# A change to a kernel

A Trainium2 kernel in raw Bass. Each change is traced through the code before it is run; then its result is given, and at the end why.

## The inputs

From the reference program:

~~~python
D_MODEL = 1024
BATCH = 1
SEQ = 256
DEPTH = 2
SSM_WIDTH = D_MODEL // 2
SSM_GROUP = 16
SSM_GROUPS = SSM_WIDTH // SSM_GROUP
SSM_STATE = 64
ATTN_WIDTH = D_MODEL - SSM_WIDTH
ATTN_HEAD_DIM = 64
ATTN_HEADS = ATTN_WIDTH // (2 * ATTN_HEAD_DIM)
IN_COLS = SSM_WIDTH + 3 * ATTN_WIDTH
D_FF = 2752
N_EXPERTS = 8
TOP_K = 2
D_FF_EXPERT = 3584
N_DENSE = (DEPTH + 1) // 2
N_MOE = DEPTH // 2
Q_BLOCK = 128
NORM_EPS = 1e-6
STEP_MIN = 1e-3
STEP_MAX = 1e-1
kernel_name = "hymba_style_s5_diffattn_moe_encoder"
~~~

The reference program's inputs, by name, type and shape:

~~~text
x: float32 [1, 256, 1024]
g_mix: float32 [2, 1024]
w_in: float32 [2, 1024, 2048]
ssm_lambda_re: float32 [2, 2, 32, 64]
ssm_lambda_im: float32 [2, 2, 32, 64]
ssm_log_step: float32 [2, 2, 32]
ssm_b_re: float32 [2, 2, 32, 64, 16]
ssm_b_im: float32 [2, 2, 32, 64, 16]
ssm_c_re: float32 [2, 2, 32, 16, 64]
ssm_c_im: float32 [2, 2, 32, 16, 64]
ssm_d: float32 [2, 512]
w_glu: float32 [2, 512, 512]
b_glu: float32 [2, 512]
g_ssm_out: float32 [2, 512]
lambda_q1: float32 [2, 64]
lambda_k1: float32 [2, 64]
lambda_q2: float32 [2, 64]
lambda_k2: float32 [2, 64]
g_subln: float32 [2, 128]
w_out: float32 [2, 1024, 1024]
g_ffn: float32 [2, 1024]
dense_w_gate: float32 [1, 1024, 2752]
dense_w_up: float32 [1, 1024, 2752]
dense_w_down: float32 [1, 2752, 1024]
w_router: float32 [1, 1024, 8]
b_router: float32 [1, 8]
moe_w_gate: float32 [1, 8, 1024, 3584]
moe_w_up: float32 [1, 8, 1024, 3584]
moe_w_down: float32 [1, 8, 3584, 1024]
g_final: float32 [1024]
~~~

## The kernel

This version passes the check below. Parts that the changes do not touch are left out, as marked.

~~~python
import math
from contextlib import ExitStack
import numpy as np
import concourse.bass as bass
from concourse import mybir
ALU = mybir.AluOpType
ACT = mybir.ActivationFunctionType
F32 = mybir.dt.float32
F32R = mybir.dt.float32r
I32 = mybir.dt.int32
U32 = mybir.dt.uint32
AX = mybir.AxisListType
P = 128
D = 1024
KT = D // P
SEQ = 256
TT = SEQ // P
DEPTH = 2
SW = 512
FT = SW // P
GROUP, STATE = 16, 64
NG = SW // GROUP
GP = NG // 2
ST = GP * 2
PAIRS = GP // 2
NCH = SEQ // 2
# ... lines 27 to 56 left out
STEPS = max(GP + 3, ATN_AT[-1] + 3)
def beside(i):
    work = []
    for k, at in enumerate(ZQKV_AT):
        if at == i:
            work.append((f"zqkv{k}", "A"))
            if k == 0:
                work += [(f"loc{d}", "D") for d in range(2)]
    for h in range(HEADS):
        at = i - HEAD_AT[h]
# ... lines 67 to 153 left out
    at, turn, filled = {}, {}, [0] * (PLACES + ONCE)
# ... lines 155 to 164 left out
before = {}
PLACED, LANDED = placed()
def encoder(nc, x, consts, rows, params, bmat, cmat, dmat, wmix, wglu, wrouter, wdense, wmoe, tokens, out):
    with ExitStack() as ctx:
# ... lines 169 to 173 left out
        ps = ctx.enter_context(nc.psum_tensor("ps", [P, 8, 512], F32))
# ... lines 175 to 185 left out
        hT = sb("hT", [P, KT, SEQ])
# ... lines 187 to 196 left out
        exact = sb("exact", [P, P + TT * SEQ], F32R)
# ... lines 198 to 224 left out
        sb("hidden_and_picks", [P, 2 * 2 * SEQ + 2 * HC + 2 * TT * CAP])
        slots = sb("slots", [P, 2, SEQ], F32R)
# ... lines 227 to 231 left out
        xh = sb("xh", [P, KT, SEQ], F32R)
        xl = sb("xl", [P, KT, SEQ], F32R)
        hidh = sb("hidh", [P, 2, SEQ], F32R)
        hidl = sb("hidl", [P, 2, SEQ], F32R)
        hv = sb("hv", [P, 2, HC])
        pick = sb("pick", [P, 2, TT, CAP])
        wT = sb("wT", [P, 2, SEQ])
# ... lines 239 to 253 left out
        bw = sb("bw", [P, PAIRS, 2, 2, P])
        cw = sb("cw", [P, 2, ST, 64])
        loc = sb("loc", [P, PAIRS, P])
        phase = sb("phase", [P, 2, SEQ])
        turns = sb("turns", [P, 2, 2, SEQ])
        trig = sb("trig", [P, 3, 3, SEQ])
        ush = sb("ush", [P, PAIRS, NCH + 1])
        usw = sb("usw", [P, PAIRS, NCH])
        small = sb("small", [P, 20, ST])
        fold = sb("fold", [P, 2, 2 * ST])
        v = sb("v", [P, TT, 512])
        uT = sb("uT", [P, FT, SEQ])
        yq = uT
        qk = sb("qk", [P, 2, HEADS, SEQ])
        cyt = sb("cyt", [P, KT + 2 * FT, SEQ])
        half = [hT[:, 4 * k:4 * k + 4].rearrange("p f t -> p (f t)") for k in range(2)]
        lent = raw[:, PLACE[LENT[0]]:PLACE[LENT[-1]] + 1].rearrange("p b n -> p (b n)")
        outs = [ybuf[:], half[0]]
        def part(at, *shape):
            names = "abcd"[:len(shape)]
            sizes = dict(zip(names, shape))
            flat = lent[:, at * SEQ:at * SEQ + math.prod(shape) * SEQ]
            return flat.rearrange(f"p ({' '.join(names)} t) -> p {' '.join(names)} t", **sizes)
        ri2 = part(0, 2)
        st = part(2, 3, 2)
        ro = part(8, 2, 2, 2)
        S = hn[:].rearrange("p h (m q t) -> p h m q t", m=2, q=TT)
        AT = hT[:, 0:2]
        diag = hT[:, 2:4].rearrange("p m (q t) -> p m q t", q=TT)
        osq = hT[:, 4:8].rearrange("p (k a) t -> p k a t", k=2)
        ctmp = lent.rearrange("p (r i n) -> p r i n", r=2, n=32)
        btmp = lent[:, 0:8 * SEQ].rearrange("p (r d k a h) -> p r d k a h", r=2, d=2, k=PAIRS, a=2)
        qT, kT = qk[:, 0], qk[:, 1]
        wg = qk[:].rearrange("p a (f b) t -> p (a f) (b t)", b=2)
        cat, yt, th = cyt[:, 0:KT], cyt[:, KT:KT + FT], cyt[:, KT + FT:KT + 2 * FT]
        bt = cyt[:].rearrange("p (k r) (d m) -> p k r d m", k=PAIRS, d=2)
        bth = cyt[:].rearrange("p (k r) (d a j h) -> p k r d a j h", k=PAIRS, d=2, a=2, j=2)
        ident = cst[:, C_ID:C_ID + P]
        ones = cst[:, C_ONE:C_ONE + P]
        identr, distr = exact[:, 0:P], exact[:, P:P + TT * SEQ]
        names = """in_x0 in_x1 in_cst in_par in_b in_c in_glu in_wr out_done unit_done emptied_act emptied_dve act_chain
            dve_chain sumsq rstd hn_ready small_act small_dve cw_ready phase_ready frac_ready trig_ready bu_ready
            bu_read bu_turned ri_ready scanned summed c_done gin gtanh g_ready gss_done gss_root qs_ready
            score_ready sums_ready diag_ready normed cat_ready hi_done lo_done piece_done silu_done
            hv_ready turned hid_hi hid_lo dense_added lg_done routed_exp ex_done gain_in sel_ready pos_done
            tagged rows_tagged tables_ready order_ready final_ready products in_d u_zero in_ush in_usw lamb_ready in_yq in_yq_last in_id
            fsumsq frstd xh_part xl_part scale_ready dense_half hn_out in_tokens in_exact
            final_gain final_sum final_mean final_root final_inverse
            picked meta_done meta_out in_rows in_light_rows gathered xh_half xl_half xlight_done
            slots_ready acc_act acc_dve scattered added
            light_done light_silu lv_ready light_turned light_hid light_half light_act light_dve
            in_hn o_picked o_gathered o_xh o_xl o_weighed o_turned o_ready o_half o_act o_dve o_scattered o_added""".split()
        s = {n: sem(n) for n in names}
        mix_full = [sem(f"mix_full{i}") for i in range(2)]
        raw_full = [sem(f"raw_full{i}") for i in range(RING)]
        ring_full = [sem(f"ring_full{i}") for i in range(PLACES + ONCE)]
        block = ctx.enter_context(nc.Block())
        def chunk(l, k):
            return 6 * l + k
        def last_use(c):
            return unit(c // 6, "zu", 1) if c % 6 == 0 else unit(c // 6, f"zqkv{2 * (c % 6) - 1}")
        def mix_wait(eng, c):
            eng.wait_ge(mix_full[c % 2], 16 * (c // 2 + 1))
        class Stack:
            def __init__(self, m):
                self.moe, self.n = m is not None, NC_D if m is None else NC_E
                self.shift = 0 if self.moe else SKIP
                self.m = 0 if m is None else m
                main = (3 * NC_D + SKIP) // RING - HEAVY * (3 * NC_E // RING)
                self.q0, self.c0, self.k0 = (3 * NC_D, NC_D, main) if self.moe else (0, 0, 0)
            def slot(self, j):
                return (j + self.shift) % RING
            def piece(self, j, g):
                return self.m * (3 * NC_E) + g * RING + (self.q0 + j)
            def chunk(self, c, g):
                return self.m * NC_E + g * 2 + (self.c0 + c)
            def loads(self, j, g):
                turns = self.m * (3 * NC_E // RING) + g + (self.k0 + (j + self.shift) // RING)
                return turns * 16 + (0 if self.slot(j) < SKIP else 16)
            def walk(self, eng, step):
                order = [("A", 0), ("B", 0)]
                for c in range(1, self.n):
                    order += [("A", c), ("B", c), ("D", c - 1)]
                order.append(("D", self.n - 1))
                turns = (self.n - 1) // 2
                for j in range(8):
                    step(j, 0, *order[j])
                peeled = 0 if self.moe else 1
                with eng.Fori(1, turns - peeled) as g:
                    for j in range(2, 8):
                        step(j, g, *order[j])
                for j in range(2, 8) if peeled else ():
# ... lines 346 to 351 stand in the diff
            return slice(e, e + 1) if isinstance(e, int) else bass.ds(e, 1)
        def at_least(eng, what, n):
            if not isinstance(n, int) or n > 0:
                eng.wait_ge(s[what], n)
        @block.sync
        def _(sp):
            sp.dma_start(X[:, 0], x[:, 0]).then_inc(s["in_x0"], 16)
            sp.dma_start(cst[:, 0:C_ONE], consts[:, 0:C_ONE]).then_inc(s["in_id"], 16)
            sp.dma_start(X[:, 1], x[:, 1]).then_inc(s["in_x1"], 16)
            sp.dma_start(par[:], params).then_inc(s["in_par"], 16)
            def mix(l, k):
                c = chunk(l, k)
                if k >= 2:
                    sp.wait_ge(s["unit_done"], last_use(c - 2) + 1)
                elif l:
                    sp.wait_ge(s["piece_done"], 3 * NC_D - RING + k + 1)
                sp.dma_start(mixw[:, c % 2], wmix[l, k]).then_inc(mix_full[c % 2], 16)
            def glu(l):
                sp.wait_ge(s["unit_done"], unit(l, f"map{HEADS - 1}.1") + 1)
                sp.dma_start(wg, wglu[l]).then_inc(s["in_glu"], 16)
            def spread_u(l):
                sp.wait_ge(s["u_zero"], l + 1)
                sp.wait_ge(s["emptied_act"], emptied(unit(l, "zu", 1))[1])
                for q in range(4):
                    for j in range(2):
                        to = 64 * (q % 2) + 32 * j
                        sp.dma_start(ush[to:to + 32, q // 2:PAIRS:2, j:j + NCH],
                                     uT[32 * q:32 * q + 32, :, j * NCH:(j + 1) * NCH]).then_inc(s["in_ush"], 16)
                for q in range(4):
                    for j in range(2):
                        to = 64 * (q % 2) + 32 * (1 - j)
                        sp.dma_start(usw[to:to + 32, q // 2:PAIRS:2, :],
                                     uT[32 * q:32 * q + 32, :, j * NCH:(j + 1) * NCH]).then_inc(s["in_usw"], 16)
            def gather_y(l, ft):
                sp.wait_ge(s["g_ready"], FT * l + ft + 1)
                if ft == 0:
                    sp.wait_ge(s["in_ush"], 128 * (l + 1))
                    sp.wait_ge(s["in_usw"], 128 * (l + 1))
                for b in range(2):
                    for a in range(2):
                        for j in range(2):
                            at, to = 64 * a + 32 * j, 32 * (2 * b + a)
                            sp.dma_start(yq[to:to + 32, ft, j * NCH:(j + 1) * NCH],
                                         th[at:at + 32, ft, b * NCH:(b + 1) * NCH]).then_inc(s["in_yq_last" if ft == FT - 1 else "in_yq"], 16)
            def mixer(l):
# ... lines 397 to 403 left out
                sp.dma_start(cw[:], cmat[l]).then_inc(s["in_c"], 16)
                sp.dma_start(loc[:], dmat[l]).then_inc(s["in_d"], 16)
# ... lines 406 to 416 left out
                for ft in range(1, FT - 1):
                    gather_y(l, ft)
                sp.wait_ge(s["c_done"], GP * (l + 1))
# ... lines 420 to 426 left out
                gather_y(l, FT - 1)
# ... lines 428 to 520 left out
        def _(pool):
            pool.dma_start(identr, consts[:, C_ID:C_ID + P]).then_inc(s["in_exact"], 16)
            pool.dma_start(distr, consts[:, C_DIST:C_DIST + TT * SEQ]).then_inc(s["in_exact"], 16)
            for l in range(DEPTH):
                for i in range(GP):
                    n = GP * l + i
                    b = i % 2
                    pool.wait_ge(s["scanned"], n + 1)
                    if n >= 2:
                        pool.wait_ge(s["c_done"], n - 1)
                    nc.gpsimd.tensor_tensor(ro[:, b, 0], st[:, n % 3], trig[:, n % 3, 0:1, :].to_broadcast([P, 2, SEQ]),
# ... lines 532 to 535 left out
                    nc.gpsimd.tensor_tensor(ro[:, b, 0], ro[:, b, 0], ro[:, b, 1],
                                            ALU.add).then_inc(s["summed"], 1)
# ... lines 538 to 555 left out
        def _(act):
            chain = [0]
            def link(ins):
                chain[0] += 1
                ins.then_inc(s["act_chain"], 1)
                act.wait_ge(s["act_chain"], chain[0])
# ... lines 562 to 589 left out
            def phases(l, i):
                n = GP * l + i
# ... lines 592 to 594 left out
                for d in range(2):
                    turn = small[:, 4, 2 * i + d:2 * i + d + 1]
                    c = slice(d * NCH, (d + 1) * NCH)
                    nc.scalar.activation(phase[:, 0, c], cst[:, C_T:C_T + NCH], ACT.Copy, scale=turn)
                    ins = nc.scalar.activation(phase[:, 1, c], cst[:, C_T:C_T + NCH], ACT.Identity, bias=col[:, 17:18],
# ... lines 600 to 602 left out
            def nearest(l, i):
                act.wait_ge(s["act_chain"], chain[0])
                if GP * l + i >= 2:
                    act.wait_ge(s["trig_ready"], GP * l + i - 1)
                nc.scalar.activation(turns[:, i % 2], phase[:], ACT.Copy, bias=ROUND).then_inc(s["phase_ready"], 1)
            def trigs(l, i, between=None):
                n = GP * l + i
# ... lines 610 to 618 left out
            def gelu_tanh(l, ft):
                act.wait_ge(s["gin"], FT * l + ft + 1)
                nc.scalar.activation(th[:, ft], th[:, ft], ACT.Tanh, scale=GELU_C).then_inc(s["gtanh"], 1)
            def attention(l, h, at):
                if at == T_EXP:
                    if h >= 2:
                        full(unit(l, f"turn{h - 2}"))
                    for m in range(2):
                        act.wait_ge(s["score_ready"], 2 * (HEADS * l + h) + m + 1)
                        pb = ps[:, bank(unit(l, f"map{h}.{m}"))]
                        for q in range(TT):
                            c = 4 * (h % 2) + 2 * m + q
                            ins = nc.scalar.activation(S[:, h % 2, m, q], pb[:, q * SEQ:(q + 1) * SEQ], ACT.Exp,
# ... lines 632 to 648 left out
                elif at == T_OUT:
                    u = unit(l, f"head{h}")
                    full(u)
                    nc.scalar.activation(cat[:, FT + h], ps[:, bank(u), 0:SEQ], ACT.Copy, scale=col[:, 15:16])
                    nc.scalar.activation(osq[:, h // 2, h % 2], ps[:, bank(u), 0:SEQ],
# ... lines 654 to 694 left out
            for l in range(DEPTH):
# ... lines 696 to 716 left out
                for k in range(PAIRS):
                    u = unit(l, "bt", k)
                    full(u)
                    nc.scalar.activation(bw[:, k], ps[:, bank(u)].rearrange("p (r d m) -> p r d m", r=2, d=2),
# ... lines 721 to 723 left out
                for i in range(STEPS):
                    if i + 2 < GP:
                        phases(l, i + 2)
                        trigs(l, i + 1, lambda: nearest(l, i + 2))
                    elif i + 1 < GP:
                        trigs(l, i + 1)
                    for k in range(6):
# ... lines 731 to 735 left out
                        if k < 4:
                            h = 2 * (k % 2)
                            if k < 2:
                                for a in range(2):
                                    ins = nc.scalar.activation(qT[:, h + a], pb[:, a * SEQ:(a + 1) * SEQ], ACT.Copy,
# ... lines 741 to 756 left out
                    if i % 4 == 1 and 1 < i < GP + 2:
                        gelu_tanh(l, i // 4 - 1)
                stack = Stack(None)
                act.wait_ge(s["c_done"], GP * (l + 1))
# ... lines 761 to 766 left out
                for k in range(2):
                    u = unit(l, "glu", k)
                    full(u)
                    for j in range(2):
                        f = 2 * k + j
                        ins = nc.scalar.activation(th[:, f], ps[:, GLU_BANKS[k], j * 256:j * 256 + 256], ACT.Tanh,
                                                   bias=col[:, 20 + f:21 + f], scale=0.25)
                    ins.then_inc(s["emptied_act"], 1)
                act.wait_ge(s["gss_done"], l + 1)
                nc.scalar.activation(col[:, 32:34], ps[:, 2, 0:TT], ACT.Sqrt, bias=col[:, 19:20],
                                     scale=1.0 / SW).then_inc(s["gss_root"], 1)
# ... lines 778 to 885 left out
            def over_expert(n):
                def middle():
                    act.wait_ge(s["o_turned"], n)
                    nc.scalar.activation(wT[:, 0], ps[:, 7, 0:SEQ], ACT.Copy).then_inc(s["o_ready"], 1)
# ... lines 890 to 923 left out
        def _(dve):
            chain = [0]
            def link(ins):
                chain[0] += 1
                ins.then_inc(s["dve_chain"], 1)
                dve.wait_ge(s["dve_chain"], chain[0])
            def full(u):
                dve.wait_ge(s["unit_done"], u + 1)
            ts, tt, stt = nc.vector.tensor_scalar, nc.vector.tensor_tensor, nc.vector.scalar_tensor_tensor
# ... lines 933 to 961 left out
            def wrap(dst, src, tmp):
                link(ts(tmp, src, ROUND, None, ALU.add))
                link(stt(dst, tmp, ROUND, src, ALU.subtract, ALU.subtract))
            def scalars(l):
# ... lines 966 to 980 left out
                stt(sm[:, 8], sm[:, 9], ROUND, sm[:, 10], ALU.subtract, ALU.subtract).then_inc(s["small_dve"], 1)
# ... lines 982 to 1029 left out
                for d in range(2):
                    tt(b(0, d), b(0, d), btmp[:, 1, d], ALU.subtract)
                    ins = tt(b(1, d), b(1, d), btmp[:, 0, d], ALU.add)
                ins.then_inc(s["lamb_ready"], 1)
            def fold_c(l):
                def f(k):
                    return fold[:, k].rearrange("p (t a) -> p t a", a=1).to_broadcast([P, 2 * ST, 32])
                c = [cw[:, r].rearrange("p i (j n) -> p (i j) n", j=2) for r in range(2)]
                dve.wait_ge(s["lamb_ready"], l + 1)
                dve.wait_ge(s["in_c"], 16 * (l + 1))
                tt(ctmp[:, 0], c[0], f(1), ALU.mult)
                link(tt(ctmp[:, 1], c[1], f(1), ALU.mult))
                tt(c[0], c[0], f(0), ALU.mult)
                link(tt(c[1], c[1], f(0), ALU.mult))
                tt(c[0], c[0], ctmp[:, 1], ALU.subtract)
                stt(c[1], c[1], -1.0, ctmp[:, 0], ALU.mult, ALU.subtract).then_inc(s["cw_ready"], 1)
                dve.wait_ge(s["cw_ready"], l + 1)
            def local(l):
                dve.wait_ge(s["in_d"], 16 * (l + 1))
                for d in range(2):
                    u = unit(l, f"loc{d}")
                    full(u)
                    for a in range(2):
                        at, to = 64 * a + 32 * d, 64 * a + 32 * (1 - d)
                        blk = loc[at:at + 32, :, to:to + 32]
                        got = ps[at:at + 32, bank(u)].rearrange("p (k a n) -> p k a n", a=2, n=32)[:, :, a, :]
                        ins = tt(blk, blk, got, ALU.add)
                    ins.then_inc(s["emptied_dve"], 1)
            def fracs(l, i):
                n = GP * l + i
                dve.wait_ge(s["phase_ready"], n + 1)
                stt(turns[:, i % 2], turns[:, i % 2], ROUND, phase[:], ALU.subtract,
# ... lines 1062 to 1090 stand in the diff
                dve.wait_ge(s["ri_ready"], n + 1)
                if n >= 3:
                    dve.wait_ge(s["products"], n - 2)
                for d in range(2):
                    decay = small[:, 16, 2 * i + d:2 * i + d + 1].to_broadcast([P, NCH])
# ... lines 1096 to 1102 stand in the diff
                full(u)
                c, least = 64 + 4 * (h % 2) + 2 * m, col[:, 34 + 2 * m:36 + 2 * m]
                at_least(dve, "score_ready", 2 * (HEADS * l + h) + m - 1)
                link(nc.vector.tensor_reduce(least, ps[:, bank(u)].rearrange("p (a t) -> p a t", a=TT), axis=AX.X, op=ALU.min))
                ts(col[:, c:c + 2], least, SLOPES[h], None, ALU.mult).then_inc(s["score_ready"], 1)
            def sums(l, h):
                c = 4 * (h % 2)
                dve.wait_ge(s["emptied_act"], emptied(unit(l, f"map{h}.1"))[1])
                link(nc.vector.reciprocal(col[:, 80 + c:84 + c], col[:, 72 + c:76 + c]))
                ts(col[:, 82 + c:84 + c], col[:, 82 + c:84 + c], col[:, 14:15], None, ALU.mult).then_inc(s["sums_ready"], 1)
            def head_norm(l, b):
                dve.wait_ge(s["emptied_act"], emptied(unit(l, f"oms{b}"))[1])
                heads = cat[:, FT + 2 * b:FT + 2 * b + 2]
                link(nc.vector.reciprocal(osq[:, b], osq[:, b]))
                tt(heads, heads, osq[:, b], ALU.mult).then_inc(s["normed"], 1)
            def attention_out(l, b, at):
                for k in range(2 * at, 2 * at + 2):
                    u = unit(l, f"atn{b}.{k}")
                    full(u)
                    if b:
                        dve.wait_ge(s["emptied_dve"], emptied(unit(l, f"atn{b - 1}.{k}"))[1])
                    xs = X[:, k // 2, (k % 2) * 512:(k % 2) * 512 + 512]
                    tt(xs, xs, ps[:, bank(u)], ALU.add).then_inc(s["emptied_dve"], 1)
            def lower(stack, j, g):
                dve.wait_ge(s["hi_done"], stack.piece(j, g) + 1)
                slot = stack.slot(j)
                tt(wl[slot], raw[:, PLACE[slot]], wh[slot].bitcast(F32), ALU.subtract).then_inc(s["lo_done"], 1)
            def stream(stack, nt, more, hooks=None, middle=None):
                w = nt * P
                def hidden_lower(c, g):
                    dve.wait_ge(s["hid_hi"], stack.chunk(c, g) + 1)
                    tt(hidl[:, :, 0:w], ps[:, 6, 0:2 * w].rearrange("p (a t) -> p a t", a=2),
                       hidh[:, :, 0:w].bitcast(F32), ALU.subtract).then_inc(s["hid_lo"], 1)
                def step(j, g, kind, c):
# ... lines 1137 to 1144 left out
                    if kind == "B":
# ... lines 1146 to 1149 left out
                        else:
                            for t in range(nt):
                                ins = stt(hv[:, t], ps[:, t, HC:2 * HC], col[:, 6 + t:7 + t], hv[:, t], ALU.mult, ALU.mult)
# ... lines 1153 to 1160 left out
            for l in range(DEPTH):
# ... lines 1162 to 1168 left out
                nc.vector.memset(ush[:, :, 0:NCH + 1:NCH], 0.0).then_inc(s["u_zero"], 1)
# ... lines 1170 to 1181 left out
                for i in range(STEPS):
# ... lines 1183 to 1192 left out
                    if i < GP:
# ... lines 1194 to 1196 left out
                    if i + 2 < GP:
# ... lines 1198 to 1209 left out
                    if i % 4 == 1 and 1 < i < GP + 2:
                        gelu_in(l, i // 4 - 1)
                    if i % 4 == 2 and 2 < i < GP + 3:
                        gelu_out(l, i // 4 - 1)
                for k in range(2):
                    dve.wait_ge(s["emptied_act"], emptied(unit(l, "glu", k))[1])
                    f = slice(2 * k, 2 * k + 2)
                    link(stt(yt[:, f], th[:, f], 1.0, yq[:, f], ALU.add, ALU.mult))
                    for f in range(2 * k, 2 * k + 2):
                        ins = ts(cat[:, f], yt[:, f], par[:, l, Q_GSSM + f:Q_GSSM + f + 1], None, ALU.mult)
                    ins.then_inc(s["cat_ready"], 1)
                    f = slice(2 * k, 2 * k + 2)
                    ins = tt(th[:, f], yt[:, f], yt[:, f], ALU.mult)
                ins.then_inc(s["qs_ready"], 1)
                dve.wait_ge(s["gss_root"], l + 1)
                link(nc.vector.reciprocal(col[:, 92:94], col[:, 32:34]))
                for k in range(4):
# ... lines 1227 to 1230 left out
                    stt(xs, ps[:, bank(u)], col[:, 92 + t:93 + t], xs, ALU.mult, ALU.add).then_inc(s["emptied_dve"], 1)
                if l:
                    norm_empty(l, "fnorm", Q_GFFN)
                else:
                    for k in range(4):
                        u = unit(l, "fnorm", k)
                        dve.wait_ge(s["xh_part"], k + 1)
                        for j in range(2):
                            f = 2 * k + j
                            ins = stt(xl[:, f], ps[:, bank(u), j * 256:j * 256 + 256],
# ... lines 1241 to 1258 left out
            for t in range(TT):
                stt(hn[:, t], X[:, t], col[:, 6 + t:7 + t], gain_row[:], ALU.mult, ALU.mult).then_inc(s["hn_out"], 1)
# ... lines 1261 to 1274 left out
            for t in range(TT):
                ins = stt(lg[:, t], lgp[:, t], col[:, 6 + t:7 + t], br, ALU.mult, ALU.add)
            link(ins)
            largest(50, oh0)
            link(stt(lg, oh0, -3.0e38, lg, ALU.mult, ALU.add))
# ... lines 1280 to 1291 left out
            link(stt(rt[:, 6], pos, 1.0, sel, ALU.add, ALU.mult))
            link(ts(rt[:, 6], rt[:, 6], -1.0, None, ALU.add))
            def full_experts():
# ... lines 1295 to 1305 left out
                link(stt(col[0:1, 58:59], col[0:1, 58:59], 16.0, col[0:1, 57:58], ALU.mult, ALU.add))
                link(stt(col[0:1, 59:60], col[0:1, 59:60], 256.0, col[0:1, 58:59], ALU.mult, ALU.add))
# ... lines 1308 to 1314 left out
            def rank_experts():
                load = ps[:, 7, TT * NE:TT * NE + NE]
                link(stt(rank[:, 0], load, 8.0, numbers, ALU.mult, ALU.subtract))
# ... lines 1318 to 1397 left out
            def evict(m):
                for k in range(2):
                    at = slice(k * 512, (k + 1) * 512)
                    dve.wait_ge(s["acc_act"], 2 * m + k + 1)
                    stt(heavy_lo[:, at], ps[:, 2 + k], slot_tag[:, m % 2, 0, 2:3], heavy_hi[:, at].bitcast(F32),
                        ALU.mult, ALU.subtract).then_inc(s["acc_dve"], 1)
            def evict_light(m):
                for k in range(2):
                    at = slice(k * 512, (k + 1) * 512)
                    dve.wait_ge(s["light_act"], 2 * m + k + 1)
                    stt(light_lo[:, at], ps[:, 4 + k], slot_tag[:, m % 2, 1, 2:3], light_hi[:, at].bitcast(F32),
# ... lines 1409 to 1495 left out
            def final_scale(m):
                for t in range(TT):
# ... lines 1498 to 1504 left out
                    stt(outs[t], X[:, t], col[:, 6 + t:7 + t], gain_row[:], ALU.mult, ALU.mult).then_inc(s["final_ready"], 1)
# ... lines 1506 to 1527 left out
        def _(pe):
            mm = nc.tensor.matmul
# ... lines 1530 to 1538 left out
                    pe.wait_ge(s["hn_ready"], TT * l + t + 1)
                    turn_tokens(l, "norm", hn, t)
            def turn_tokens(l, stage, rows, t):
                for k in range(4):
                    u = unit(l, stage, k)
                    if t == 0:
                        free(u)
                    for j in range(2):
                        f = 2 * k + j
                        ins = nc.tensor.transpose(ps[:, bank(u), j * 256 + t * P:j * 256 + (t + 1) * P],
                                                  rows[:, t, f * P:(f + 1) * P], ident)
                    if t == TT - 1:
                        ins.then_inc(s["unit_done"], 1)
            def ht_ready(l, stage):
                empty_wait(unit(l, stage, 2))
                empty_wait(unit(l, stage, 3))
            def project(l, u, c, k):
                free(u)
                for j in range(2):
                    n = 2 * k + j
                    for f in range(KT):
                        ins = mm(ps[:, bank(u), j * 256:j * 256 + 256], mixw[:, c % 2, f, n * P:(n + 1) * P],
                                 hT[:, f, :], start=(f == 0), stop=(f == KT - 1))
                ins.then_inc(s["unit_done"], 1)
                return ins
            def turn_b(l):
                pe.wait_ge(s["lamb_ready"], l + 1)
                for k in range(PAIRS):
                    u = unit(l, "bt", k)
                    free(u)
                    for r in range(2):
                        for d in range(2):
# ... lines 1571 to 1588 stand in the diff
                c = cw[:].rearrange("p r (k a d) (j n) -> p r k a d j n", a=2, d=2, j=2)
                for k in range(PAIRS):
                    for r in range(2):
                        ins = mm(ps[:, bank(u), k * 64:k * 64 + 64], bt[:, k, r, d], c[:, r, k, :, d, d, :],
                                 start=(r == 0), stop=(r == 1))
                ins.then_inc(s["unit_done"], 1)
            def outputs(l, i):
                n = GP * l + i
                k = i // 2
# ... lines 1598 to 1604 stand in the diff
                        for b in range(2):
                            q = 64 * b
# ... lines 1607 to 1613 stand in the diff
            def scores(l, h):
                if h == 0:
                    empty_wait(unit(l, "zqkv3"))
                    pe.wait_ge(s["in_exact"], 32)
                to = []
                for m in range(2):
                    u = unit(l, f"map{h}.{m}")
                    free(u)
                    to.append([ps[:, bank(u), q * 256:q * 256 + 256] for q in range(TT)])
                    for q in range(TT):
                        mm(to[m][q], identr, distr[:, q * SEQ:(q + 1) * SEQ], start=(q == 0), stop=False)
                for q in range(TT):
                    for m in range(2):
                        r = slice(HD * m, HD * m + HD)
                        ins = mm(to[m][q], qT[r, h, q * P:(q + 1) * P], kT[r, h, :], start=False, stop=(q == TT - 1))
                        if q == TT - 1:
                            ins.then_inc(s["unit_done"], 1)
            def attention(l, stage):
                u, h = unit(l, stage), int(stage.split(".")[0][-1])
                free(u)
                if stage[:4] == "turn":
                    pe.wait_ge(s["diag_ready"], HEADS * l + h + 1)
                    for kt in range(TT):
                        for q in range(TT):
                            at = kt * 256 + q * P
                            for m in range(2):
                                ins = mm(ps[:, bank(u), at:at + P], S[:, h % 2, m, q, kt * P:(kt + 1) * P], diag[:, m, q],
                                         start=(m == 0), stop=(m == 1))
                elif stage[:4] == "head":
                    empty_wait(unit(l, "zqkv5"))
                    empty_wait(unit(l, f"turn{h}"))
                    for kt in range(TT):
                        ins = mm(ps[:, bank(u), 0:SEQ], v[:, kt, h * P:(h + 1) * P], AT[:, kt],
                                 start=(kt == 0), stop=(kt == TT - 1))
                elif stage[:3] == "oms":
                    empty_wait(unit(l, f"head{2 * h + 1}"))
                    ins = mm(ps[:, bank(u)], ones, osq[:, h], start=True, stop=True)
                else:
# ... lines 1652 to 1656 left out
                    for a in range(2):
                        f = FT + 2 * h + a
                        ins = mm(ps[:, bank(u), :], cat[:, f, t * P:(t + 1) * P], mixw[:, c % 2, f, :],
                                 start=(a == 0), stop=(a == 1))
                ins.then_inc(s["unit_done"], 1)
            def glu(l, k, fs):
                if fs[0] == 0:
                    pe.wait_ge(s["scanned"], GP * (l + 1))
                for f in fs:
                    for j in range(2):
                        n = 2 * k + j
                        ins = mm(ps[:, GLU_BANKS[k], j * 256:j * 256 + 256], wg[:, f, n * P:(n + 1) * P], yq[:, f],
                                 start=(f == 0 and j == 0), stop=(f == FT - 1 and j == 1))
                if fs[-1] == FT - 1:
                    ins.then_inc(s["unit_done"], 1)
            def output(l, k, fs):
# ... lines 1673 to 1676 left out
                for f in fs:
                    ins = mm(ps[:, bank(u), :], cat[:, f, t * P:(t + 1) * P], mixw[:, c % 2, f, :],
                             start=(f == 0), stop=(f == FT - 1))
                if fs[-1] == FT - 1:
                    ins.then_inc(s["unit_done"], 1)
            def zqkv(l, k):
# ... lines 1683 to 1687 left out
                else:
                    free(u)
                    t = k - 4
                    for f in range(KT):
                        ins = mm(ps[:, bank(u), :], hT[:, f, t * P:(t + 1) * P], mixw[:, chunk(l, 3) % 2, f, :],
                                 start=(f == 0), stop=(f == KT - 1))
                    ins.then_inc(s["unit_done"], 1)
            def stream(stack, nt, after_d0=None, middle=None, before_b0=None, by_columns=False):
# ... lines 1696 to 1709 left out
                def step(j, g, kind, c):
# ... lines 1711 to 1718 left out
                    if kind == "D" and by_columns and j == 3 * stack.n - 1:
                        pe.wait_ge(s["hid_lo"], k + 1)
                        for n in range(2):
                            for a in range(2):
                                for i, (x2, w2) in enumerate(((hidh, wh), (hidl, wh), (hidh, wl))):
                                    at = a * D + n * 512
                                    ins = mm(ps[:, 2 + n], x2[:, a, 0:P], w2[slot][:, at:at + 512], start=False,
# ... lines 1726 to 1728 left out
                    if kind == "D":
# ... lines 1730 to 1734 left out
                        for a, t in order:
                            for i, (x2, w2) in enumerate(((hidh, wh), (hidl, wh), (hidh, wl))):
                                for n in range(2):
                                    at = a * D + n * 512
                                    rows = slice(0, used(P, c, g) if a else P)
                                    ins = mm(ps[:, 2 + 2 * t + n], x2[rows, a, t * P:(t + 1) * P],
                                             w2[slot][rows, at:at + 512], start=first and a == 0 and i == 0, stop=last and a == 1 and i == 2)
                            if last and nt == TT and (a, t) == (1, 0):
                                ins.then_inc(s["dense_half"], 1)
                        ins.then_inc(s["piece_done"], 1)
                        if first and after_d0:
                            after_d0()
                        return
                    if kind == "A":
                        at_least(pe, "hv_ready", k if nt == TT else k - 1)
                    for t in range(nt):
                        b = t if nt == TT else c % 2
                        for f in range(4):
                            fx = f + (4 if kind == "B" else 0)
                            if nt == TT and j < 2 and t == 0 and fx % 2 == 0:
                                pe.wait_ge(s["xl_part"], fx // 2 + 1)
                            for i, (x2, w2) in enumerate(halves):
                                to, of = ps[:, b], w2[slot][:, f * 512:(f + 1) * 512]
                                if used(HC, c, g) < HC:
                                    to, of = gate_up(to, used(HC, c, g)), gate_up(of, used(HC, c, g))
                                ins = mm(to, x2[:, fx, t * P:(t + 1) * P], of,
                                         start=(fx == 0 and i == 0), stop=(fx == KT - 1 and i == 2))
                    ins.then_inc(s["piece_done"], 1)
                    if kind == "A" and c:
                        turn(c - 1, g)
                stack.walk(pe, step)
            for l in range(DEPTH):
                if l == 0:
                    pe.wait_ge(s["in_id"], 16)
                norm(l)
                ht_ready(l, "norm")
                mix_wait(pe, chunk(l, 0))
                for k in range(2):
# ... lines 1773 to 1788 stand in the diff
                        elif stage[:3] == "map":
                            if stage[-1] == "0":
                                scores(l, int(stage[3]))
                        elif stage != "glu":
                            attention(l, stage)
                    if i == GLU_END:
                        pe.wait_ge(s["in_yq_last"], 128 * (l + 1))
                        for k in range(2):
                            glu(l, k, range(FT - 1, FT))
                    if i == LOCAL_AT + 1:
                        empty_wait(unit(l, "loc1"))
                        pe.wait_ge(s["in_usw"], 128 * (l + 1))
                    if 0 < i <= GP and i % 2 == 0:
                        outputs(l, i - 2)
                    if i == GLU_AT:
                        pe.wait_ge(s["in_glu"], 16 * (l + 1))
                        pe.wait_ge(s["in_yq"], 128 * (FT - 1) * (l + 1))
                        glu(l, 0, range(FT - 1))
                        glu(l, 1, range(FT - 1))
                pe.wait_ge(s["cat_ready"], 2 * l + 1)
                for k in range(4):
                    output(l, k, range(FT // 2))
                pe.wait_ge(s["qs_ready"], l + 1)
                for t in range(TT):
                    for f in range(FT):
                        ins = mm(ps[:, 2, t:t + 1], th[:, f, t * P:(t + 1) * P], ones[:, 0:1], start=(f == 0),
                                 stop=(f == FT - 1))
                ins.then_inc(s["gss_done"], 1)
                for k in range(4):
                    output(l, k, range(FT // 2, FT))
                for t in range(TT):
                    empty_wait(unit(l, "out", 2 * t + 1))
# ... lines 1821 to 1824 left out
            for f in range(KT):
                if f % 2 == 0:
                    empty_wait(unit(DEPTH - 1, "fnorm", f // 2))
                for t in range(TT):
                    ins = mm(ps[:, 0, t * NE:(t + 1) * NE], hT[:, f, t * P:(t + 1) * P], wr[:, f, :],
# ... lines 1830 to 1833 left out
            mm(ps[:, 6, 0:NE], tri, rt[:, 4, 0], start=True, stop=True)
            mm(ps[:, 6, NE:2 * NE], ones, rt[:, 4, 0], start=True, stop=False)
            mm(ps[:, 6, NE:2 * NE], tri, rt[:, 4, 1], start=False, stop=True).then_inc(s["pos_done"], 1)
            mm(ps[:, 7, 2 * NE:3 * NE], ones, rt[:, 4, 0], start=True, stop=False)
            mm(ps[:, 7, 2 * NE:3 * NE], ones, rt[:, 4, 1], start=False, stop=True).then_inc(s["pos_done"], 1)
            def heavy(letter, c):
# ... lines 1840 to 1843 left out
                if letter == "D":
# ... lines 1845 to 1847 left out
                    for a in range(2):
                        for i, (x2, w2) in enumerate(((hidh, wh), (hidl, wh), (hidh, wl))):
                            for n in range(2):
                                at = a * D + n * 512
                                ins = mm(ps[:, 2 + n], x2[:, a, 0:P], w2[:, at:at + 512],
# ... lines 1853 to 1862 left out
                for f in range(4):
                    fx = f + (4 if letter == "B" else 0)
                    for i, (k, w2) in enumerate(((0, wh), (1, wh), (0, wl))):
                        ins = mm(ps[:, gate_bank(c)], xheavy[m % 2][:, k, fx], w2[:, f * 512:(f + 1) * 512],
                                 start=(fx == 0 and i == 0), stop=(fx == KT - 1 and i == 2))
                ins.then_inc(s["piece_done"], 1)
            def light(letter, c):
# ... lines 1870 to 1873 left out
                if letter == "D":
# ... lines 1875 to 1877 left out
                    for n in range(2):
                        for q in range(2):
                            at = q * D + n * 512
                            ins = mm(ps[LCAP * q:LCAP * q + LCAP, 4 + n], lhid[:, q], part[:, at:at + 512], start=(x == 0),
                                     stop=(x == NC_E - 1), tile_position=(0, LCAP * q))
# ... lines 1883 to 1893 left out
                for f in range(4):
                    fx = f + (4 if letter == "B" else 0)
                    of = part[:, f * 512:(f + 1) * 512].rearrange("p (a n) -> p a n", a=2)
                    for q in range(2):
                        to = ps[LCAP * q:LCAP * q + LCAP, 1, 0:SEQ].rearrange("p (a n) -> p a n", a=2)
                        ins = mm(to, xlight[:, m % 2, fx], of[:, :, q * P:(q + 1) * P], start=(fx == 0),
                                 stop=(fx == KT - 1), tile_position=(0, LCAP * q))
# ... lines 1901 to 1909 left out
            def meta(n):
# ... lines 1911 to 1919 left out
                for t in range(TT):
                    ins = mm(ps[:, 7, 0:3], pick[:, light, t], tags[:, light, t], start=(t == 0), stop=(t == TT - 1))
# ... lines 1922 to 1939 left out
            def gather_first_light():
                pe.wait_ge(s["picked"], 2)
                for f in range(KT):
                    for t in range(TT):
                        ins = mm(ps[:, 7, f * LCAP:(f + 1) * LCAP], hn[:, t, f * P:(f + 1) * P], pick[:, 1, t, 0:LCAP],
                                 start=(t == 0), stop=(t == TT - 1))
                ins.then_inc(s["gathered"], 1)
            def spread(to, of_light, t, k, first, last):
                at = slice(k * 512, (k + 1) * 512)
                for i, part in enumerate((light_hi, light_lo) if of_light else (heavy_hi, heavy_lo)):
                    ins = mm(to, slots[:, of_light, t * P:(t + 1) * P], part[:, at], start=first and i == 0,
# ... lines 1951 to 2015 left out
            def over_expert(n):
# ... lines 2017 to 2023 left out
                for f in range(KT):
                    for t in range(TT):
                        ins = mm(ps[:, 4 + f // 4, (f % 4) * P:(f % 4 + 1) * P], hn[:, t, f * P:(f + 1) * P],
# ... lines 2027 to 2032 left out
                for k in range(2 * TT):
# ... lines 2034 to 2038 left out
                    mm(ps[:, SCATTER[k]], wT[:, 0, t * P:(t + 1) * P], ybuf[:, j * 512:(j + 1) * 512],
                       start=True, stop=True).then_inc(s["o_scattered"], 1)
            pe.wait_ge(s["picked"], 1)
            for f in range(KT):
                for t in range(TT):
                    ins = mm(ps[:, 4 + f // 4, (f % 4) * P:(f % 4 + 1) * P], hn[:, t, f * P:(f + 1) * P],
# ... lines 2045 to 2060 left out
def constants():
# ... lines 2062 to 2067 left out
    for q in range(TT):
        c[:, C_DIST + q * SEQ:C_DIST + (q + 1) * SEQ] = np.abs(2 * p[:, None] + q - key[None, :])
# ... lines 2070 to 2072 left out
def kernel(**inputs):
# ... lines 2074 to 2079 left out
    def by_state(g):
        return g.reshape(DEPTH, 2, GP, 2, STATE).transpose(0, 3, 4, 2, 1).reshape(DEPTH, P, ST)
# ... lines 2082 to 2084 left out
    par = np.concatenate([
        by_feature(a["g_mix"], KT), by_feature(a["g_ffn"], KT), by_feature(a["ssm_d"], FT),
        by_feature(a["b_glu"], FT), by_feature(a["g_ssm_out"], FT), by_feature(a["g_subln"], 1),
# ... lines 2088 to 2100 left out
    bmat = bmat.reshape(DEPTH, P, KT + 2 * FT, SEQ)
# ... lines 2102 to 2112 left out
    wglu = chunks(a["w_glu"], FT, 1)[:, 0]
# ... lines 2114 to 2140 left out
    tokens = nc.dram_tensor("tokens", (SEQ, D), F32).ap()
# ... lines 2142 to 2144 left out
    return np.ascontiguousarray(got).reshape(1, SEQ, D)
~~~

## The check

Each version is built for the chip and then run in the instruction-level simulator with its race detector on. The run must end, and the outputs must be finite and agree with the reference within bounds. A version can fail by a data race, a semaphore race, a deadlock, NaN or inf, wrong values, a read of memory that it has not written, or a refusal by the build. The simulator fills memory that was never written with NaN and refuses most reads of bytes that still belong to an earlier tile. The race detector takes semaphore waits and drains, with what follows from them, as order. Queue order serves between TensorE's matmuls and transposes, except in the row-tile case below; on another engine it does not order a compute instruction's write after an earlier compute instruction's read, whatever the distance. It also counts as data races, when nothing orders them, two engines on one PSUM bank and 32-partition quadrant, reads included; two matmuls from different row tiles of one tiling mode into one bank and quadrant; and two Pool instructions in which different Q7 cores both read or both write the same 16 partitions, the cores being counted from each operand's start partition. A wait on an engine's compute instruction covers its earlier compute instructions. Most reads of SBUF or PSUM bytes last written under another tensor's name are refused, padding included.

## Change 1, to the kernel above

~~~diff
--- before.py
+++ after.py
@@ -346,6 +346,10 @@
                     step(j, turns - 1, *order[j])
                 for j in range(2 + 6 * turns, 3 * self.n):
                     step(j, 0, *order[j])
+        def scan_bank(n):
+            return n % 3
+        def y_bank(ft):
+            return ps[:, 3, ft % 2 * SEQ:ft % 2 * SEQ + SEQ]
         def gate_bank(c):
             return 1 if c == 1 else 0
         def one(e):
@@ -1062,29 +1066,28 @@
                         ALU.subtract).then_inc(s["frac_ready"], 1)
             def gelu_in(l, ft):
                 dve.wait_ge(s["c_done"], GP * l + 4 * (ft + 1))
-                y = ps[:, 2 + ft % 2, 0:SEQ]
+                y = y_bank(ft)
                 link(nc.vector.tensor_copy(yt[:, ft], y))
                 link(tt(th[:, ft], yt[:, ft], y, ALU.mult))
                 link(ts(th[:, ft], th[:, ft], 0.044715, 1.0, ALU.mult, ALU.add))
                 tt(th[:, ft], th[:, ft], y, ALU.mult).then_inc(s["gin"], 1)
             def gelu_out(l, ft):
                 dve.wait_ge(s["gtanh"], FT * l + ft + 1)
-                stt(th[:, ft], th[:, ft], 1.0, ps[:, 2 + ft % 2, 0:SEQ], ALU.add, ALU.mult).then_inc(s["g_ready"], 1)
+                stt(th[:, ft], th[:, ft], 1.0, y_bank(ft), ALU.add, ALU.mult).then_inc(s["g_ready"], 1)
             def rotate_in(l, i):
                 n = GP * l + i
-                b = i % 2
                 dve.wait_ge(s["trig_ready"], n + 1)
                 dve.wait_ge(s["bu_ready"], n + 1)
                 if n:
                     dve.wait_ge(s["ri_ready"], n)
-                bu = ps[:, b].rearrange("p (r t) -> p r t", r=2)
+                bu = ps[:, scan_bank(n)].rearrange("p (r t) -> p r t", r=2)
                 tt(ri2[:], bu[:, ::-1, :], trig[:, n % 3, 1:3, :], ALU.mult).then_inc(s["bu_read"], 1)
                 dve.wait_ge(s["bu_read"], n + 1)
                 tt(bu, bu, trig[:, n % 3, 0:1, :].to_broadcast([P, 2, SEQ]), ALU.mult).then_inc(s["bu_turned"], 1)
             def add_in(l, i):
                 n = GP * l + i
                 dve.wait_ge(s["bu_turned"], n + 1)
-                bu = ps[:, i % 2].rearrange("p (r t) -> p r t", r=2)
+                bu = ps[:, scan_bank(n)].rearrange("p (r t) -> p r t", r=2)
                 tt(bu, bu, ri2[:], ALU.add).then_inc(s["ri_ready"], 1)
             def scan(l, i):
                 n = GP * l + i
@@ -1096,7 +1099,7 @@
                     for r in range(2):
                         c = r * SEQ + d * NCH
                         ins = nc.vector.tensor_tensor_scan(st[:, n % 3, r, d * NCH:(d + 1) * NCH], decay,
-                                                           ps[:, i % 2, c:c + NCH], 0.0, ALU.mult, ALU.add)
+                                                           ps[:, scan_bank(n), c:c + NCH], 0.0, ALU.mult, ALU.add)
                 ins.then_inc(s["scanned"], 1)
             def score(l, h, m):
                 u = unit(l, f"map{h}.{m}")
@@ -1571,18 +1574,21 @@
                             at = (2 * r + d) * P
                             ins = nc.tensor.transpose(ps[:, bank(u), at:at + P], bt[:, k, r, d], ident)
                     ins.then_inc(s["unit_done"], 1)
-            def bu(l, i):
+            def bu_pair(l, i):
                 n = GP * l + i
-                if n >= 2:
+                if n > 2:
                     pe.wait_ge(s["scanned"], n - 1)
-                k, q = i // 2, 64 * (i % 2)
+                k = i // 2
                 for d in range(2):
-                    u = ush[q:q + 64, k, NCH:0:-1] if d else ush[q:q + 64, k, 0:NCH]
                     for r in range(2):
                         c = r * SEQ + d * NCH
-                        ins = mm(ps[:, i % 2, c:c + NCH], bw[q:q + 64, k, r, d, :], u, start=True, stop=True,
-                                 tile_position=(q, 0))
-                ins.then_inc(s["bu_ready"], 1)
+                        for b in range(2):
+                            q = 64 * b
+                            u = ush[q:q + 64, k, NCH:0:-1] if d else ush[q:q + 64, k, 0:NCH]
+                            ins = mm(ps[:, scan_bank(n + b), c:c + NCH], bw[q:q + 64, k, r, d, :], u, start=True, stop=True,
+                                     tile_position=(q, 0))
+                            if d == 1 and r == 1:
+                                ins.then_inc(s["bu_ready"], 1)
             def local(l, d):
                 u = unit(l, f"loc{d}")
                 free(u)
@@ -1598,7 +1604,7 @@
                 ft, c = k // 2, k % 2 * NCH
                 if i % 4 == 0 and FT * l + ft >= 2:
                     pe.wait_ge(s["g_ready"], FT * l + ft - 1)
-                mm(ps[:, 2 + ft % 2, c:c + NCH], loc[:, k, :], usw[:, k, :], start=True, stop=False)
+                mm(y_bank(ft)[:, c:c + NCH], loc[:, k, :], usw[:, k, :], start=True, stop=False)
                 pe.wait_ge(s["summed"], n + 2)
                 for d in range(2):
                     for r in range(2):
@@ -1607,7 +1613,7 @@
                             a = ro[:, b, 0, r, d * NCH:(d + 1) * NCH]
                             if d:
                                 a = a[:, ::-1]
-                            ins = mm(ps[q:q + 64, 2 + ft % 2, c:c + NCH], cw[:, r, 2 * (i + b) + d, :], a, start=False,
+                            ins = mm(y_bank(ft)[q:q + 64, c:c + NCH], cw[:, r, 2 * (i + b) + d, :], a, start=False,
                                      stop=(d == 1 and r == 1), tile_position=(0, q))
                             if d == 1 and r == 1:
                                 ins.then_inc(s["c_done"], 1)
@@ -1773,16 +1779,15 @@
                     project(l, unit(l, "zu", k), chunk(l, 0), k)
                 turn_b(l)
                 for i in range(STEPS):
-                    if 0 < i < GP - 1:
-                        bu(l, i + 1)
+                    if i % 2 and i < GP - 1:
+                        bu_pair(l, i + 1)
                     for stage, _ in beside(i):
                         if stage[:4] == "zqkv":
                             zqkv(l, int(stage[4:]))
                             if stage == "zqkv0":
                                 empty_wait(unit(l, "bt", PAIRS - 1))
                                 pe.wait_ge(s["in_ush"], 128 * (l + 1))
-                                bu(l, 0)
-                                bu(l, 1)
+                                bu_pair(l, 0)
                         elif stage[:3] == "loc":
                             pe.wait_ge(s["cw_ready"], l + 1)
                             local(l, int(stage[3:]))
~~~

### Trace

1. The hunks, in order.
- New helpers: `scan_bank(n)` = n % 3 (banks 0, 1, 2), and `y_bank(ft)` = bank 3, columns 0:256 for even ft and 256:512 for odd ft.
- `gelu_in`, `gelu_out`: the reads of y move from bank 2 + ft % 2 to `y_bank(ft)`.
- `rotate_in`, `add_in`, `scan`: bank i % 2 becomes n % 3, with n = GP * l + i.
- `bu` becomes `bu_pair`: four matmuls for n and four for n+1, alternating row tiles 0 and 64. The guard `n >= 2` becomes `n > 2`, and `bu_ready` rises twice.
- `outputs`: both matmul targets move to `y_bank(ft)`; the `g_ready` wait is unchanged.
- The PE loop calls `bu_pair(l, i + 1)` at odd i < GP - 1, and `bu_pair(l, 0)` after zqkv0.

2. Constants. NG = 32, GP = 16, PAIRS = 8, FT = 4, NCH = 128, SEQ = 256. One scan block takes 2 * 256 fp32 = 512 columns, a whole bank. Two y halves take 512 columns, also one bank. Shapes fit.

3. Coverage of pairs. Odd i from 1 to 13 gives pairs (2,3), (4,5), ..., (14,15), and the first call gives (0,1). All 16 blocks are made once per layer. In each pair the last matmuls, d = 1 and r = 1, increment `bu_ready` for b = 0 and then b = 1. PE matmuls complete in program order, so count n+1 still means block n is complete. That place closes.

4. Could pairing deadlock? At step i the pair n = i+1 waits `scanned` >= n - 1 = i, which is the scan of block i - 1. Blocks up to i have already been issued by the preceding pair, so that scan does not need the new pair. For i = 13, n = 14 waits for 13, block 12. The exact place of the DVE calls is left out, but the data dependence forms no cycle.

5. Bank reuse in `bu_pair`. Block n goes to n % 3, last held by block n - 3; block n+1 goes to (n+1) % 3, last held by n - 2. The wait `scanned` >= n - 1 means blocks 0..n-2 are scanned, which covers both. For n = 4: banks 1 and 2, earlier blocks 1 and 2, wait 3. Good. For l = 1, n = 16: banks 1 and 2, earlier blocks 13 and 14, wait 15. Good.

6. What of n = 2? The line is `if n > 2:`, so there is no wait. Block 2 goes to bank 2, new to the scan. Block 3 goes to 3 % 3 = bank 0, which holds block 0. The old guard `n >= 2` waited for `scanned` >= 1 here. Now PE at step 1 of layer 0 writes bank 0 with nothing in this function ordering it after block 0's `rotate_in`, `add_in` and `scan`.

7. Does something else on PE order that write? The DVE chain on block 0 needs `trig_ready`, then `bu_ready`, then the multiply, add and scan, ending in `scanned` = 1. The only printed PE waits on `scanned` are in `bu_pair` and `glu`. `outputs(l, 0)`, which waits for `summed`, comes at step 2, after the pair. The unit waits in `free(u)` between the two calls are left out and could in principle cover DVE work. None is shown to cover `scan(0)`. On the printed lines this is an unordered write against DVE reads and writes of bank 0.

8. The same n = 2 call has a PE-against-PE side. Block 0 was written to bank 0 from row tile 0 (q = 0), and block 3 is written there from row tile 64 (q = 64). Queue order does not serve across row tiles of one tiling mode in one bank and quadrant, and the PSUM page says different row tiles may not write one bank at once. With no wait on `scanned`, this pair of writes has no ordering in the printed path either. For later pairs the wait supplies it, since a scan follows the earlier tile's `bu_ready`.

9. Within one pair, row tile 0 writes bank n % 3 and row tile 64 writes (n+1) % 3. These always differ, so the interleaving itself is legal.

10. Now `y_bank`. Does PE write bank 3 for ft+1 while DVE still reads bank 3 for ft? `gelu_in(l, 0)` is at DVE step 5 and reads bank 3 columns 0:256 after `c_done` >= 4. `gelu_out(l, 0)` is at step 6, after `gtanh`. On PE, `outputs(l, 4)` is at step 6 with ft = 1, and it starts with `mm(y_bank(ft)[:, c:c + NCH], loc[:, k, :], ...)` into bank 3, columns 256:384.

11. Its guard is `if i % 4 == 0 and FT * l + ft >= 2`. For l = 0, ft = 1 it is false, so there is no wait. For ft = 2 (i = 8) it waits `g_ready` >= 1, which is ft = 0 finished, while `gelu_in(l, 1)` and `gelu_out(l, 1)` at steps 9 and 10 are the readers that matter. For ft = 3 it waits 2, and the readers of ft = 2 finish at 3. The guard protects the half used two turns earlier, but not the bank.

12. Do neighbouring waits cover it? `bu_pair(0, 6)` at step 5 waits `scanned` >= 5, a scan of block 4, which does not depend on `gelu_in(0)`. Then `summed` >= 6 needs the scan of block 5 only, and it comes after the first matmul. `gelu_out(0)` also waits on ACT's tanh. No printed PE wait names `gin`, or the `g_ready` of ft - 1.

13. Disjoint columns do not help. The PSUM page reports that a TensorE write against a VectorE read in one bank and 32-partition quadrant collides even at different columns. Both accesses span all four quadrants. The checker counts that pair as a data race.

14. Accumulation bits in bank 3. `start=True` for the next k clears the bank's bits but leaves the data. Each earlier group has had its stop before the next begins, in PE program order, so no open sum is lost. No wrong value comes from there.

15. Cross-layer y: ft = 0 of l = 1 has guard 4 >= 2 and waits `g_ready` >= 3, but layer 0's glu waits `in_yq_last`, which follows `gather_y` and `g_ready` = 4. That one is closed.

16. Weighing. Two independent orderings are missing. The n = 2 pair overwrites bank 0 before `scanned` = 1, and `outputs` for ft = 1, 2, 3 shares bank 3 with gelu readers. The first is met earliest, at step 1 of layer 0; an actual early overwrite could also spoil values, but the race detector would report it first. The second recurs at three places per layer, so hidden unit waits are unlikely to cover them all. The forecast is a data race.

Verdict before the run: it fails with a data race (chance of passing: 4 in 100).

### Result

The version failed with a data race.

~~~text
PsumBankConflict: PSUM bank conflict (core 0): PE WRITE(ps) and the earlier PE WRITE(ps) both use PSUM bank 0, partitions 0-31, and nothing orders them: the earlier instruction is PE instruction #103 and engine PE is only synchronized with PE instructions through #80. PSUM collision: two Tensor Engine matmuls from different row tiles (stationary operands at SBUF partitions 0 and 64, tiling mode 64x128) write the same PSUM bank quadrant (partitions 0-127 and 0-127) without ordering. The PE array runs different row tiles of one tiling mode concurrently; on trn2 this is NRT error 1004 (PSUM_COLLISION) at 4 or more fp32 columns per matmul and silently wrong sums at 1-2 columns.
Prior Instruction I-7791 :  PE Matmult out=[dt.float32@ps_set+384:[[4096, 128], [1, 128]]] in=[dt.float32@ush_set+128:[[1032, 64], [-1, 128]], dt.float32@bw_set+384:[[4096, 64], [1, 128]]] start_tensor_calc=True stop_tensor_calc=True tile_size=(64, 128) tile_position=(0, 0)  update:S[bu_ready]++1
Current Instruction I-7830 :  PE Matmult out=[dt.float32@ps_set:[[4096, 128], [1, 128]]] in=[dt.float32@ush_set+66177:[[1032, 64], [1, 128]], dt.float32@bw_set+262656:[[4096, 64], [1, 128]]] start_tensor_calc=True stop_tensor_calc=True tile_size=(64, 128) tile_position=(64, 0) 
~~~

## Trying a fix

Step 8 found it: instruction I-7791, block 0 from tile (0, 0), and I-7830, block 3 from (64, 0), share bank 0 unordered. `if n > 2:` must admit n = 2. Steps 11 to 13 show bank 3 likewise needs `g_ready` for the preceding half.

~~~diff
--- before.py
+++ after.py
@@ -1577,5 +1577,5 @@
             def bu_pair(l, i):
                 n = GP * l + i
-                if n > 2:
+                if n >= 2:
                     pe.wait_ge(s["scanned"], n - 1)
                 k = i // 2
@@ -1603,6 +1603,6 @@
                 k = i // 2
                 ft, c = k // 2, k % 2 * NCH
-                if i % 4 == 0 and FT * l + ft >= 2:
-                    pe.wait_ge(s["g_ready"], FT * l + ft - 1)
+                if i % 4 == 0 and FT * l + ft >= 1:
+                    pe.wait_ge(s["g_ready"], FT * l + ft)
                 mm(y_bank(ft)[:, c:c + NCH], loc[:, k, :], usw[:, k, :], start=True, stop=False)
                 pe.wait_ge(s["summed"], n + 2)
~~~

At n = 2, `scanned` >= 1 orders block 0 before block 3. At `outputs(l, 4)`, `g_ready` >= 4 * l + 1 ends the previous half's reads. The new risk is deadlock: that call and `gelu_out(l, 0)` both stand at step 6. Blocks 6 and 7 are issued at step 5, so VectorE likely reaches it, though its step order is left out. Bank 2's earlier use is another risk, likely covered by existing waits. Chance of passing: 82 in 100.

The patched version passed the check.

The run confirms that the patched version passes; it was not run on a chip. `if n >= 2:` cures the reported fault, and the pairs and three scan banks stay. The `g_ready` hunk closes the bank 3 gap that the printed lines show, but no run tested it alone. It gives up the overlap of the next half's first matmuls with `gelu_in`, the tanh and `gelu_out` of the half before.

## Why change 1 failed

The deciding rule stands in the check and on the Trainium skill's PSUM page: two matmuls from different row tiles of one tiling mode need ordering in one bank and quadrant, and queue order does not supply it. Before the change, `if n >= 2:` with two banks made block 2 wait for `scanned` >= 1 and block 3 for 2, each after the scan of the bank's last block.

The same page's rule for two engines decides bank 3: a TensorE write against a VectorE read collides even at disjoint columns. Banks 2 and 3 in turn protected the old lines, with a guard that looked two values of ft back.

A chip is exposed too: nothing keeps block 3 from overwriting block 0 before its scan. How often the accesses would meet in time was not run.

The trace in hindsight. Steps 6 and 8 decided it. Step 16 led with the overwrite before the scan; the report names the PE pair of step 8, from the same missing wait. Step 7 left open whether an omitted `free(u)` wait ordered the writes, and the message settles that none did for this pair.

The second fault, steps 10 to 13, was not reached by the failing run. The patched version mends it in the same try, so no run showed it; step 16's view that hidden waits would not cover it stays a likely reading of left-out lines.

To carry over. When matmuls are grouped into one call and their PSUM banks rotate by a new count, recompute the first guarded trip for every block the call writes. When two buffers that one engine writes and another reads, in the same quadrants, move into one bank, a guard that looked two uses back has to look one use back, unless another wait already orders them.
